# A change to a kernel

A Trainium2 kernel in Tile. Each change is traced through the code before it is run; then its result is given, and at the end why.

## The inputs

From the reference program:

~~~python
D_MODEL = 1024
BATCH = 1
SEQ = 256
DEPTH = 1
GRID_W = 64
CTX_LEN = 256
W_CONV = 1024
CONV_K = 31
W_LRU = 1024
LRU_HEADS = 8
LRU_HEAD_DIM = W_LRU // LRU_HEADS
LRU_CONV_K = 4
LRU_C = 8.0
N_GROUPS = 4
EXPERTS_PER_GROUP = 4
N_EXPERTS = N_GROUPS * EXPERTS_PER_GROUP
TOP_K_IN_GROUP = 2
D_EXPERT = 512
EPS = 1e-6
SPLITS = (W_CONV, 2 * W_CONV, 2 * W_CONV + W_LRU, 2 * W_CONV + 2 * W_LRU, 2 * W_CONV + 2 * W_LRU + D_MODEL)
REC0 = 2 * W_CONV + W_LRU
REC1 = 2 * W_CONV + 2 * W_LRU
IN_COLS = 2 * W_CONV + 2 * W_LRU + 2 * D_MODEL
kernel_name = "hybrid_conformer_rglru_hmoe_prefix_block"
~~~

The reference program's inputs, by name, type and shape:

~~~text
x: float32 [1, 256, 1024]
c: float32 [1, 1024]
ctx: float32 [1, 256, 1024]
c_ctx: float32 [1024]
w_ada: float32 [1, 1024, 6144]
b_ada: float32 [1, 6144]
g_mix: float32 [1, 1024]
w_in: float32 [1, 1024, 6144]
b_in: float32 [1, 6144]
conv_w: float32 [1, 31, 1024]
conv_b: float32 [1, 1024]
ln_g: float32 [1, 1024]
ln_b: float32 [1, 1024]
w_pa: float32 [1, 1024, 1024]
lru_conv_w: float32 [1, 4, 1024]
lru_conv_b: float32 [1, 1024]
w_r_f: float32 [1, 8, 128, 128]
b_r_f: float32 [1, 8, 128]
w_i_f: float32 [1, 8, 128, 128]
b_i_f: float32 [1, 8, 128]
lam_f: float32 [1, 1024]
w_r_b: float32 [1, 8, 128, 128]
b_r_b: float32 [1, 8, 128]
w_i_b: float32 [1, 8, 128, 128]
b_i_b: float32 [1, 8, 128]
lam_b: float32 [1, 1024]
w_pb: float32 [1, 1024, 1024]
w_o: float32 [1, 1024, 1024]
g_ffn: float32 [1, 1024]
w_grp: float32 [1, 1024, 4]
b_grp: float32 [1, 4]
w_er: float32 [1, 1024, 16]
b_er: float32 [1, 16]
w_gate: float32 [1, 16, 1024, 512]
w_up: float32 [1, 16, 1024, 512]
w_down: float32 [1, 16, 512, 1024]
g_final: float32 [1024]
~~~

## The kernel

This version passes the check below. Parts that the changes do not touch are left out, as marked.

~~~python
from contextlib import ExitStack
import concourse.bass as bass
import concourse.tile as tile
from concourse import mybir
from concourse._compat import with_exitstack
F32 = mybir.dt.float32
F32R = mybir.dt.float32r
BF = mybir.dt.bfloat16
I32 = mybir.dt.int32
AF = mybir.ActivationFunctionType
ALU = mybir.AluOpType
AX = mybir.AxisListType
PSUM = bass.MemoryType.PSUM
D = 1024
N = 256
NEXP = 16
FE = 512
EPS = 1e-6
XR0 = 3072
CAP = 64
STATIC = (8, 9, 10, 11)
NB = 15
NT = 7
NR = 4
NE = 8
L1, L2, L3, L4 = 5, 1, 3, 1
RANKS = (2, 4, 0, 8, 6)
LN2 = 0.6931471805599453
LN2_HI = 355.0 / 512.0
@with_exitstack
def hybrid_block(ctx: ExitStack, tc: tile.TileContext, a, out):
    nc = tc.nc
    V, S, P, T = nc.vector, nc.scalar, nc.gpsimd, nc.tensor
    dma, dma2, dma3 = nc.sync.dma_start, nc.scalar.dma_start, nc.gpsimd.dma_start
    in_order = [True]
    def io(ins):
        if in_order[0]:
            tc.keep_in_program_order(ins)
        return ins
    def pool(stack, name, side="left", **kw):
        return stack.enter_context(tc.tile_pool(name=name, bufs=1, side=side, **kw))
    cp = pool(ctx, "const")
    bp = pool(ctx, "big")
    wp = pool(ctx, "weights")
    front = ctx.enter_context(ExitStack())
    fp = pool(front, "front")
    ps = ctx.enter_context(tc.tile_pool(name="ps", bufs=1, space=PSUM))
    def big(shape, dt, name):
        return bp.tile(list(shape), dt, name=name, tag="b8", bufs=NB)
    def tmp(shape, dt=F32, name="t2"):
        return cp.tile(list(shape), dt, name=name, tag="t2", bufs=NT)
    def bank(tag, bufs, shape=(128, 512), dt=F32):
        return ps.tile(list(shape), dt, name=tag, tag=tag, bufs=bufs)
    def accum(i):
        return bank(("acca", "accb")[i % 2], 2)
    def misc(shape=(128, 512), dt=F32):
        return bank("misc", 2, shape, dt)
    def side_bank(shape=(128, 512)):
        return bank("side", 2, shape)
    def raw_tile(shape):
        return wp.tile(list(shape), F32, name="raw", tag="raw", bufs=NR)
    def bcast_rows(ap, n):
        return bass.AP(tensor=ap.tensor, offset=ap.offset, ap=[[0, 128], [1, n]])
    def after(ins, event):
        tc.add_manual_dep(ins.ins, event.ins.name,
                          mybir.DependencyInfo(mybir.DependencyClass.NoSync, mybir.DependencyReason.DATA),
                          reason="prefetch order")
    cc = cp.tile([128, 8, 2], F32, name="cc")
    io(dma(cc[:, :, 0], a["c"][0].rearrange("(p k) -> p k", k=8)))
    io(dma2(cc[:, :, 1], a["c_ctx"].rearrange("(p k) -> p k", k=8)))
    xt = big([128, 2, D], F32, "xt")
    xv = a["x"][0].rearrange("(b p) d -> p b d", p=128)
    io(dma(xt, xv))
    wada = a["w_ada"][0].rearrange("(p k) c -> p k c", k=8)
    jp = tmp([128, 128], I32, name="jp")
    io(P.iota(jp, pattern=[[1, 128]], base=0, channel_multiplier=-1))
    slots0 = cp.tile([128, 129], F32, name="slots0")
    io(P.iota(slots0, pattern=[[1, 129]], base=0, channel_multiplier=0,
           allow_small_or_imprecise_dtypes=True))
    slots = slots0[:, 1:129]
    ident = cp.tile([128, 128], F32, name="ident")
    io(V.tensor_scalar(ident, jp, 0.0, None, op0=ALU.is_equal))
    utri = cp.tile([128, 128], BF, name="utri")
    io(V.tensor_scalar(utri, jp, 0.0, None, op0=ALU.is_gt))
    onesb = cp.tile([128, 128], BF, name="onesb")
    io(V.memset(onesb, 1.0))
    tri4 = cp.tile([128, 4, 4], F32, name="tri4")
    io(V.tensor_tensor(tri4, slots0[:, 0:4, None].to_broadcast([128, 4, 4]),
                       slots0[:, None, 0:4].to_broadcast([128, 4, 4]), op=ALU.is_gt))
    inv = fp.tile([128, 128], F32, name="inv")
    io(V.memset(inv, 1.0 / D))
    bsel = fp.tile([44, 12], F32R, name="bsel")
    io(V.tensor_scalar(bsel, jp[0:44, 0:12], 0.0, None, op0=ALU.is_equal))
    io(V.tensor_scalar(bsel[32:44, :], jp[32:44, 32:44], 0.0, None, op0=ALU.is_equal))
    rsel = fp.tile([128, 4], F32, name="rsel")
    idh = ident.rearrange("p (h i r) -> p h i r", h=2, i=2)
    io(V.tensor_tensor(rsel.rearrange("p (i r) -> p i r", i=2), idh[:, 0, :, 0:2], idh[:, 1, :, 0:2], op=ALU.add))
    bhl = fp.tile([44, 512], F32R, name="bhl")
    io(V.tensor_scalar(bhl, slots0[0:44, 0:1].to_broadcast([44, 512]), 0.0, None, op0=ALU.mult))
    th = cp.tile([128, 8, 2], F32, name="th")
    io(S.activation(th, cc, AF.Tanh, scale=0.5))
    sc = fp.tile([128, 8, 32], F32, name="sc")
    io(V.memset(sc, 0.0))
    io(V.scalar_tensor_tensor(th, th, 1.0, cc, op0=ALU.add, op1=ALU.mult))
    io(V.tensor_scalar(sc[:, :, 0:2], th, 0.5, None, op0=ALU.mult))
    bada = a["b_ada"][0].rearrange("(g j c) -> g j c", j=4, c=512)
    adas = tc.dram_tile([2, 4, 512], F32, name="adas")
    def ada_group(g):
        arow = tmp([128, 512], name="arow")
        brow = tmp([128, 512], name="brow")
        for j in range(4):
            dma(brow[32 * j:32 * j + 1, :], bada[g, j:j + 1])
        pm = misc()
        for k in range(8):
            w = raw_tile([128, 2048])
            dma(w, wada[:, k, 2048 * g:2048 * g + 2048])
            for j in range(4):
                T.matmul(pm[32 * j:32 * j + 1, :], sc[:, k, 0:1], w[:, 512 * j:512 * j + 512],
                         start=(k == 0), stop=(k == 7))
            yield
        for j in range(4):
            o = arow[32 * j:32 * j + 1, :]
            V.tensor_tensor(o, pm[32 * j:32 * j + 1, :], brow[32 * j:32 * j + 1, :], op=ALU.add)
            dma(adas[g - 1, j:j + 1], o)
    side_work = []
    def step():
        while side_work:
            try:
                return next(side_work[0])
            except StopIteration:
                side_work.pop(0)
# ... lines 132 to 134 left out
    rows = big([128, 2, D], F32, "rows")
    VI, NV, small_loads = {}, 0, []
    brows = tmp([12, 512], name="brows")
    rows3 = rows[0:3, 1]
    small_loads.append((rows3[0:1], a["g_mix"]))
    small_loads.append((rows3[1:3], a["b_ada"][0, 0:2048].rearrange("(r c) -> r c", c=D)))
    small_loads.append((brows, a["b_in"][0].rearrange("(r c) -> r c", c=512)))
    for name, ap in (("conv_w", a["conv_w"][0]), ("conv_b", a["conv_b"]), ("ln_g", a["ln_g"]),
                     ("ln_b", a["ln_b"]), ("lcw", a["lru_conv_w"][0]), ("lcb", a["lru_conv_b"]),
                     ("bxr", a["b_in"][:, XR0:XR0 + D]),
# ... lines 145 to 148 left out
                     ("bib", a["b_i_b"].rearrange("l h d -> l (h d)"))):
        n = ap.shape[0]
        VI[name] = NV
        small_loads.append((rows[NV:NV + n, 0], ap))
        NV += n
    def some_small(n):
        for dst, src in small_loads[:n]:
            io(dma(dst, src))
        del small_loads[:n]
    def wload(src):
        raw = raw_tile((128, 4, 512))
        io(dma(raw, src))
        return raw
    for s4 in range(4):
        for i in range(2):
            wsc[s4, i] = big([128, 8, 256], F32, "wsc")
            io(dma(wsc[s4, i], wada[:, :, 1024 * i + 256 * s4:1024 * i + 256 * s4 + 256]))
            some_small(2)
        if s4 % 2:
# ... lines 168 to 170 left out
    def wload(src):
        raw = raw_tile((128, 4, 512))
        io(dma(raw, src))
        return raw
    MAGIC = 0x5F3759DF
    def rsqrt(m, shape, alloc, e=V):
        y = alloc(shape, "rsy")
        t = alloc(shape, "rst")
        h = alloc(shape, "rsh")
        io(e.tensor_scalar(y.bitcast(I32), m.bitcast(I32), 1, None, op0=ALU.logical_shift_right))
        io(e.tensor_scalar(y.bitcast(I32), y.bitcast(I32), -1, MAGIC, op0=ALU.mult, op1=ALU.add))
        io(e.tensor_scalar(h, m, -0.5, None, op0=ALU.mult))
        for _ in range(3):
            io(e.tensor_tensor(t, y, y, op=ALU.mult))
            io(e.tensor_tensor(t, t, h, op=ALU.mult))
            io(e.scalar_tensor_tensor(y, t, 1.5, y, op0=ALU.add, op1=ALU.mult))
        return y
    def row_rstd(ssq, name):
        m = cp.tile([128, 2], F32, name=name)
        io(V.tensor_scalar(m, ssq, EPS, None, op0=ALU.add))
        return rsqrt(m, [128, 2], lambda s, n: cp.tile(s, F32, name=name + n))
    xnT = [big([128, 4, 512], F32, f"xnT{i}") for i in range(2)]
    def norm_scaled(si, src):
        xn = big([128, 2, D], F32, "xn")
        ssq = cp.tile([128, 2], F32, name=f"ssq{si}")
        for b in range(2):
            io(S.activation(xn[:, b], src[:, b], AF.Square, scale=1.0 / 32.0, accum_out=ssq[:, b:b + 1]))
        rs = row_rstd(ssq, f"rm{si}")
        for b in range(2):
            io(S.activation(xn[:, b], src[:, b], AF.Copy, scale=rs[:, b:b + 1]))
        return xn
    def norm_turned(si, xn):
        for b in range(2):
            for h in range(2):
                pt = misc((128, 4, 128))
                for q in range(4):
                    t = 4 * h + q
                    io(T.transpose(pt[:, q, :], xn[:, b, 128 * t:128 * t + 128], ident))
                c0 = 256 * si + 128 * b
                io(V.tensor_copy(xnT[h][:, :, c0:c0 + 128], pt))
    xn_x = norm_scaled(1, xt)
    hxh, hxl = [], []
    for i in range(2):
        hxh.append(big([128, 4, 512], F32R, f"hxh{i}"))
        hxl.append(big([128, 4, 512], F32R, f"hxl{i}"))
    v3 = cp.tile([128, 8, 3], F32, name="v3")
    mod = cp.tile([128, 2, 2, 8], F32, name="mod")
    gsc = cp.tile([128, 2, 8], F32, name="gsc")
    def modulate(rr, c0, ts):
        hxs = {}
        for t in ts:
            hxs[t] = tmp([128, 256], name="hxt")
            io(V.tensor_scalar(hxs[t], xnT[t // 4][:, t % 4, c0:c0 + 256], gsc[:, rr, t:t + 1], mod[:, 0, rr, t:t + 1],
                               op0=ALU.mult, op1=ALU.add))
            io(S.activation(hxh[t // 4][:, t % 4, c0:c0 + 256], hxs[t], AF.Copy))
        for t in ts:
            hi, lo = (x[t // 4][:, t % 4, c0:c0 + 256] for x in (hxh, hxl))
            io((V if rr == 0 else P).tensor_tensor(lo, hxs[t], hi.bitcast(F32), op=ALU.subtract))
    def modulation_sums(s4):
        pm = misc((128, 256))
        for k in range(8):
            for i in range(2):
                r = 64 * (k % 2) + 32 * i
                io(T.matmul(pm[r:r + 32, :], sc[:, k], wsc[s4, i][:, k], start=(k < 2), stop=(k > 5)))
        return pm
    def modulation(s4, pm):
# ... lines 237 to 240 left out
        for q in range(2):
            io(T.matmul(pa[:, q].rearrange("p i r -> p (i r)"), arow[:, 128 * q:128 * q + 128], rsel,
                        start=True, stop=True))
        io(V.tensor_tensor(mod[:, :, :, ts], pa.rearrange("p q i r -> p i r q"),
                        v3[:, ts, 1:3].rearrange("p q i -> p i q")[:, :, None].to_broadcast([128, 2, 2, 2]), op=ALU.add))
        io(V.scalar_tensor_tensor(gsc[:, :, ts], mod[:, 1, :, ts], 1.0,
                               v3[:, None, ts, 0].to_broadcast([128, 2, 2]), op0=ALU.add, op1=ALU.mult))
        modulate(0, 256, (2 * s4, 2 * s4 + 1))
    lo_share = [2]
    def wsplit(raw):
        hi = wp.tile([128, 4, 512], F32R, name="wh", tag="wh", bufs=2)
        lo = wp.tile([128, 4, 512], F32R, name="wl", tag="wl", bufs=2)
        for ks in (slice(0, 2), slice(2, 4)):
            io(S.activation(hi[:, ks], raw[:, ks], AF.Copy))
        n = lo_share[0]
        for e, ks in ((V, slice(0, n)), (P, slice(n, 2)), (P, slice(max(n, 2), 4))):
            if ks.stop > ks.start:
                io(e.tensor_tensor(lo[:, ks], raw[:, ks], hi[:, ks].bitcast(F32), op=ALU.subtract))
        return hi, lo
    def mms(ops, start, stop, w=1):
        first, final = {}, {}
        n = [(i, pr) for i in range(len(ops)) for pr in ((0, 0), (0, 1) if w == 0 else (1, 0))] + \
            [(i, (1, 0) if w == 0 else (0, 1)) for i in range(len(ops))]
        for j, (i, pr) in enumerate(n):
            first.setdefault(id(ops[i][0]), j)
            final[id(ops[i][0])] = j
        for j, (i, pr) in enumerate(n):
            o, l, r = ops[i]
            ins = io(T.matmul(o, l[pr[0]], r[pr[1]], start=start and first[id(o)] == j,
                              stop=stop and final[id(o)] == j))
        return ins
    last = [None]
    def add_bias(o, i):
        io(T.matmul(o, bsel[:, i:i + 1].to_broadcast([44, 128]), bhl, start=True, stop=False))
    def project(act, w, c0, bias=None, split=False, between=None):
        wv = w.rearrange("(k p) c -> p k c", p=128)
        o = [accum(0), accum(1)]
        if bias is not None:
            for b in range(2):
                add_bias(o[b], bias)
        def part(h):
            return wsplit(wload(wv[:, 4 * h:4 * h + 4, c0:c0 + 512]))
        parts = [part(0), part(1)] if between else None
        for h in range(2):
            wh, wl = parts[h] if parts else part(h)
            for bs in ((0,), (1,)) if split and h else ((0, 1),):
                last[0] = mms([(o[b], [x(4 * h + k, b) for x in act], (wh[:, k], wl[:, k]))
                               for k in range(4) for b in bs], start=(h == 0 and bias is None), stop=(h == 1))
# ... lines 289 to 293 left out
    def cm(t):
        return lambda kk, b: t[:, kk, 128 * b:128 * b + 128]
    def to_cm(src):
        pt = misc((128, 4, 128))
        for q in range(4):
            T.transpose(pt[:, q, :], src[:, 128 * q:128 * q + 128], ident)
        return pt
    zpad = []
    def glu_gate(ov, ou):
        ts = []
        for b in range(2):
            ts.append(tmp([128, 512]))
            io(S.activation(ts[b], ov[b], AF.Tanh, scale=0.5))
            io(V.scalar_tensor_tensor(ts[b], ts[b], 1.0, ou[b], op0=ALU.add, op1=ALU.mult))
        return ts
    def glu(h, ts):
        z = big([128, 4, 4, 94], F32, f"zpad{h}")
        P.memset(z[:, :, :, 0:15], 0.0)
        P.memset(z[:, :, :, 79:94], 0.0)
        for b in range(2):
            S.activation(z[:, :, 2 * b:2 * b + 2, 15:79],
                         to_cm(ts[b]).rearrange("p q (r w) -> p q r w", r=2), AF.Copy, scale=0.5)
        zpad.append(z)
        for q in range(4):
            t = 4 * h + q
            S.activation(yc[:, t].rearrange("p (r w) -> p r w", r=4), z[:, q, :, 0:64], AF.Identity,
                         scale=vec("conv_w", t, 0), bias=vec("conv_b", t))
    def glu_products(c0, h, w):
        mms([(og[c0][b], [x(4 * h + k, b) for x in hx], (w[0][:, k], w[1][:, k]))
             for k in range(4) for b in range(2)], start=False, stop=(h == 1))
    pms = modulation_sums(0)
    pv = side_bank((128, 8, 3))
    for t in range(8):
        io(T.transpose(pv[:, t], rows3[:, 128 * t:128 * t + 128], ident[0:3, 0:3]))
    io(V.tensor_copy(v3, pv))
    io(V.tensor_copy(bhl[0:12, :], brows))
    io(V.tensor_tensor(bhl[32:44, :], brows, bhl[0:12, :].bitcast(F32), op=ALU.subtract))
    norm_turned(1, xn_x)
    og = {c0: [accum(0), accum(1)] for c0 in (1024, 0)}
    for c0 in (1024, 0):
        for b in range(2):
# ... lines 335 to 349 left out
    ct = big([128, 2, D], F32, "ct")
    dma(ct, a["ctx"][0].rearrange("(b p) d -> p b d", p=128))
    cn = norm_scaled(0, ct)
    gs = glu_gate(og[1024], og[0])
    def context_rows():
        norm_turned(0, cn)
        for t in range(0, 8, 2):
            modulate(1, 0, (t, t + 1))
    oy0 = project(hx, win, 2048, 4, between=context_rows)
    in_order[0] = False
    lo_share[0] = 1
    pv = side_bank((128, 8, 64))
    for t in range(8):
        T.transpose(pv[:, t, 0:NV], rows[0:NV, 0, 128 * t:128 * t + 128], ident[0:NV, 0:NV])
    vt = cp.tile([128, 8, NV], F32, name="vt")
    S.activation(vt, pv[:, :, 0:NV], AF.Copy)
    def vec(name, t, off=0):
        i = VI[name] + off
        return vt[:, t, i:i + 1]
    yc = big([128, 8, 256], F32, "yc")
    glu(0, gs)
    def c16(name):
        return cp.tile([128, 8, 2], F32, name=name)
    lam = vt[:, :, VI["lam_f"]:VI["lam_f"] + 2]
    mx, ab, ee, ng, gt, sx, n8, p4 = (c16(n) for n in ("mx", "ab", "ee", "ng", "gt", "sx", "n8", "p4"))
    zz, z2, pol = ng, gt, sx
    V.tensor_scalar(mx, lam, -1.0, 0.0, op0=ALU.mult, op1=ALU.max)
    V.scalar_tensor_tensor(ab, mx, 2.0, lam, op0=ALU.mult, op1=ALU.add)
    V.tensor_scalar(ab, ab, 87.0, None, op0=ALU.min)
    V.memset(sx, 1.0)
    V.memset(ng, 0.0)
    for j in range(6, -1, -1):
# ... lines 382 to 384 left out
        V.scalar_tensor_tensor(ng, gt, st_, ng, op0=ALU.mult, op1=ALU.add)
        V.tensor_scalar(gt, gt, 2.0 ** -st_ - 1.0, 1.0, op0=ALU.mult, op1=ALU.add)
        V.tensor_tensor(sx, sx, gt, op=ALU.mult)
# ... lines 388 to 390 left out
        V.tensor_tensor(ee, ee, ab, op=ALU.mult)
        V.tensor_scalar(ee, ee, -1.0 / j, 1.0, op0=ALU.mult, op1=ALU.add)
    V.tensor_tensor(ee, ee, sx, op=ALU.mult)
    V.tensor_scalar(zz, ee, 2.0, None, op0=ALU.add)
    V.reciprocal(zz, zz)
    V.tensor_tensor(zz, zz, ee, op=ALU.mult)
    V.tensor_tensor(z2, zz, zz, op=ALU.mult)
    V.tensor_scalar(pol, z2, 1.0 / 17.0, 1.0 / 15.0, op0=ALU.mult, op1=ALU.add)
    for cf in (13, 11, 9, 7, 5, 3, 1):
        V.tensor_tensor(pol, pol, z2, op=ALU.mult)
        V.tensor_scalar(pol, pol, 1.0 / cf, None, op0=ALU.add)
    V.tensor_tensor(pol, pol, zz, op=ALU.mult)
    V.scalar_tensor_tensor(pol, pol, 2.0, mx, op0=ALU.mult, op1=ALU.add)
    V.tensor_scalar(n8, pol, -8.0, None, op0=ALU.mult)
    V.tensor_scalar(p4, pol, 4.0, None, op0=ALU.mult)
    lnh = c16("lnh")
    V.tensor_scalar(lnh, vt[:, :, VI["ln_g"]:VI["ln_g"] + 2], 0.5, None, op0=ALU.mult)
    wex = (a["w_gate"][0], a["w_up"][0], a["w_down"][0])
    PAT = "b" * (L1 + L2 + L3) + "r" * NR + "hlhl" + "b" * L4
    groups = [("s", 0, 2), ("s", 2, 2)] + [("d", r, 4 if r == 8 else 2) for r in RANKS]
    chunks = []
    for g, (_, _, ne) in enumerate(groups):
        for key, kk in ((0, 8), (1, 8), (2, 4)):
            for h in range(2):
                for i in range(ne):
                    chunks.append((g, key, i, h, kk))
    wt = {}
    nxt = [0, 0]
    eps = []
    def chunk_tile(m):
        nxt[1] += 1
        kind = PAT[(nxt[1] - 1) % len(PAT)]
        if kind == "b":
            return big([128, m, 2048 // m], F32, "ew")
        tag, bufs = {"r": ("raw", NR), "h": ("wh", 2), "l": ("wl", 2)}[kind]
        return wp.tile([128, m, 2048 // m], F32, name="ew", tag=tag, bufs=bufs)
    def load_chunk(p, key, i, h, kk, idx=None):
        m = kk // 2
        t = wt[p, key, i, h] = chunk_tile(m)
        if idx is None:
            src = wex[key][STATIC[groups[p][1] + i]].rearrange("(p k) c -> p k c", k=kk)
            return dma(t, src[:, m * h:m * h + m, :])
        return P.indirect_dma_start(out=t.rearrange("p k c -> p (k c)"), out_offset=None,
                                    in_=wex[key].rearrange("e (r k) c -> (e r) (k c)", k=m),
                                    in_offset=bass.IndirectOffsetOnAxis(ap=idx[:, i, h:h + 1], axis=0))
    def next_items():
        pd = eps[0].tile([128, 2, 2], F32, name="pd", tag="pd", bufs=2)
        wd = eps[0].tile([128, 2, 2], F32, name="wd", tag="wd", bufs=2)
        idx = eps[0].tile([128, 2, 2], I32, name="idx", tag="idx", bufs=2)
        for i in range(2):
            m = eps[0].tile([128, 1], F32, name="im", tag="im", bufs=2)
            sel = eps[0].tile([128, 16], F32, name="isel", tag="isel", bufs=2)
            q = eps[0].tile([128, 2, 16], F32, name="iq", tag="iq", bufs=2)
# ... lines 444 to 447 left out
            V.tensor_scalar(sel, iota16, m, None, op0=ALU.is_equal)
            sb = sel[:, None].to_broadcast([128, 2, 16])
            for src, dst in ((posl, pd), (w16, wd)):
                V.tensor_tensor(q, src, sb, op=ALU.mult)
# ... lines 452 to 457 left out
    def load(n, event=None):
        for c in chunks[nxt[0]:nxt[0] + n]:
            kind, r, ne = groups[c[0]]
            ins = load_chunk(*c, idx=None if kind == "s" else idxd[:, r:r + ne])
            if event is not None:
                after(ins, event)
            nxt[0] += 1
    wr = cp.tile([128, 8, 20], F32, name="wr")
    br20 = cp.tile([128, 20], F32, name="br20")
# ... lines 467 to 535 left out
    def gelu_branch(h, oy=None):
        oy = oy or project(hx, win, 2560, 5)
        for b in range(2):
            q2 = tmp([128, 512])
            S.activation(q2, oy[b], AF.Square)
            P.tensor_scalar(q2, q2, 0.044715, 1.0, op0=ALU.mult, op1=ALU.add)
            V.tensor_tensor(q2, q2, oy[b], op=ALU.mult)
            S.activation(q2, q2, AF.Tanh, scale=0.7978845608028654)
            V.scalar_tensor_tensor(q2, q2, 1.0, oy[b], op0=ALU.add, op1=ALU.mult)
            S.activation(gT[:, 4 * h:4 * h + 4, 128 * b:128 * b + 128], to_cm(q2), AF.Copy, scale=0.5)
    tg = {}
    def gate_branch(i, h):
        if i not in tg:
            tg[i] = big([128, 2, D], F32, f"tga{i}")
        og = project(hx, win, 4096 + 1024 * i + 512 * h, 8 + 2 * i + h)
        for b in range(2):
            S.activation(tg[i][:, b, 512 * h:512 * h + 512], og[b], AF.Tanh, scale=0.5)
# ... lines 553 to 572 left out
    ev_hx = last[0]
    load(L1, ev_hx)
    for t in range(8):
        yo = yc[:, t].rearrange("p (r w) -> p r w", r=4)
# ... lines 577 to 587 left out
        T.matmul(pvr, inv, q2, start=(t == 0), stop=(t == 7))
    lm = tmp([128, 256], name="lm")
    V.tensor_scalar(lm, pvr, EPS, None, op0=ALU.add)
# ... lines 591 to 593 left out
    for t in range(8):
        V.tensor_tensor(yc[:, t], yc[:, t], ly, op=ALU.mult)
        w2 = tmp([128, 256])
        S.activation(w2, yc[:, t], AF.Identity, scale=lnh[:, t, 0:1], bias=lnh[:, t, 1:2])
        t2 = tmp([128, 256])
        S.activation(t2, w2, AF.Tanh)
        V.scalar_tensor_tensor(t2, t2, 1.0, w2, op0=ALU.add, op1=ALU.mult)
        S.activation(ah[:, t], t2, AF.Copy)
        P.tensor_tensor(al[:, t], t2, ah[:, t].bitcast(F32), op=ALU.subtract)
    lo_share[0] = 2
    mg = big([128, 2, D], F32, "mg")
    for h in range(2):
        hs = slice(512 * h, 512 * h + 512)
        ob = project((cm(mh), cm(ml)), a["w_pb"][0], 512 * h)
        for b in range(2):
            V.scalar_tensor_tensor(mg[:, b, hs], tg[1][:, b, hs], 1.0, ob[b], op0=ALU.add, op1=ALU.mult)
    ev_pb = last[0]
    load(L2, ev_pb)
    gh = big([128, 8, 256], F32R, "gh")
    gl = big([128, 8, 256], F32R, "gl")
    for h in range(2):
        hs = slice(512 * h, 512 * h + 512)
        oa = project((cm(ah), cm(al)), a["w_pa"][0], 512 * h)
        for b in range(2):
            t2 = tmp([128, 512])
            V.scalar_tensor_tensor(t2, tg[0][:, b, hs], 1.0, oa[b], op0=ALU.add, op1=ALU.mult)
            V.tensor_tensor(mg[:, b, hs], mg[:, b, hs], t2, op=ALU.add)
            t3 = tmp([128, 4, 128])
            S.activation(t3, to_cm(mg[:, b, hs]), AF.Copy, scale=0.5)
            sl = (slice(None), slice(4 * h, 4 * h + 4), slice(128 * b, 128 * b + 128))
            S.activation(gh[sl], t3, AF.Copy)
            V.tensor_tensor(gl[sl], t3, gh[sl].bitcast(F32), op=ALU.subtract)
    ev_pa = last[0]
    load(L3, ev_pa)
    adv = adas.rearrange("g j c -> (g j c)")
    rw1 = big([128, 2, D], F32, "rw1")
    rw2 = big([128, 2, D], F32, "rw2")
    gt1, gff, sc2, gs = rw1[:, 0], rw1[:, 1], rw2[:, 0], rw2[:, 1]
    for t, ap in ((gt1, adv[0:1024]), (gff, a["g_ffn"][0]), (sc2, adv[2048:3072])):
        after(dma(t, bcast_rows(ap, D)), ev_pb)
    sh8 = cp.tile([128, 8], F32, name="sh8")
    after(dma(sh8, adv[1024:2048].rearrange("(p k) -> p k", k=8)), ev_pb)
    V.scalar_tensor_tensor(sc2, sc2, 1.0, gff, op0=ALU.add, op1=ALU.mult)
    V.tensor_tensor(gs, gt1, sc2, op=ALU.mult)
    shk = tmp([8, 128], name="shk")
    after(dma(shk, adv[1024:2048].rearrange("(k p) -> k p", p=128)), ev_pb)
    psh = side_bank((128, 8))
    T.transpose(psh, shk, ident[0:8, 0:8])
    shT = cp.tile([128, 8], F32, name="shT")
    V.tensor_copy(shT, psh)
    psr = side_bank((128, 20))
    for k in range(8):
        T.matmul(psr, shT[:, k:k + 1].to_broadcast([128, 128]), wr[:, k], start=(k == 0), stop=(k == 7))
    V.tensor_tensor(br20, br20, psr, op=ALU.add)
    ssq2 = cp.tile([128, 2, 2], F32, name="ssq2")
    xs = big([128, 2, D], F32, "xs")
    for b in range(2):
        P.tensor_tensor(xs[:, b], xt[:, b], sc2, op=ALU.mult)
    xsh = big([128, 2, 8, 128], F32R, "xsh")
    xsl = big([128, 2, 8, 128], F32R, "xsl")
    lg20 = cp.tile([128, 2, 20], F32, name="lg20")
    plg = [None, None]
    for h in range(2):
        hs = slice(512 * h, 512 * h + 512)
        oo = project((cm(gh), cm(gl)), a["w_o"][0], 512 * h, split=True)
        for b in range(2):
            t3 = tmp([128, 512])
            V.tensor_tensor(t3, oo[b], gs[:, hs], op=ALU.mult)
            x_ins = V.tensor_tensor(xs[:, b, hs], xs[:, b, hs], t3, op=ALU.add)
            t2 = tmp([128, 512])
            after(V.tensor_tensor(t2, oo[b], gt1[:, hs], op=ALU.mult), x_ins)
            V.tensor_tensor(xt[:, b, hs], xt[:, b, hs], t2, op=ALU.add)
            xsT = tmp([128, 4, 128], name="xsT")
            S.activation(xsT, to_cm(xs[:, b, hs]), AF.Copy)
            S.activation(t2, xt[:, b, hs], AF.Square, scale=1.0 / 32.0, accum_out=ssq2[:, b, h:h + 1])
            if h == 0:
                plg[b] = side_bank((128, 20))
            for k in range(4 * h, 4 * h + 4):
                T.matmul(plg[b], xsT[:, k % 4], wr[:, k], start=(k == 0), stop=(k == 7))
            xk = xs[:, b, hs].rearrange("t (p k) -> t k p", k=8)
            ps_ = slice(64 * h, 64 * h + 64)
            S.activation(xsh[:, b, :, ps_], xk, AF.Copy)
# ... lines 676 to 678 left out
    eps.append(ep)
    load(NR + 4)
    rp = pool(front, "route", side="right")
    C2 = 2 * CAP
    r2s = []
    for b in range(2):
        ms = cp.tile([128, 1], F32, name=f"ms{b}")
        V.scalar_tensor_tensor(ms, ssq2[:, b, 0:1], EPS, ssq2[:, b, 1:2], op0=ALU.add, op1=ALU.add)
        r2s.append(rsqrt(ms, [128, 1], lambda s, n: cp.tile(s, F32, name=f"r2{b}" + n)))
        V.scalar_tensor_tensor(lg20[:, b], plg[b], r2s[b], br20, op0=ALU.mult, op1=ALU.add)
    def small(shape, name, dt=F32):
        return rp.tile([128] + shape, dt, name=name)
    def onehot(dst, at, n):
        m = at.shape[2]
        for b in range(2):
            V.tensor_tensor(dst[:, b].rearrange("t (e s) -> t e s", s=n),
                            slots[:, None, 0:n].to_broadcast([128, m, n]),
                            at[:, b, :, None].to_broadcast([128, m, n]), op=ALU.is_equal)
    def gather(dst, sg, ns, kb):
        pr = side_bank((128, ns))
        for b in range(2):
            T.matmul(pr, r2s[b].to_broadcast([128, 128]), sg[:, b].bitcast(F32), start=(b == 0), stop=(b == 1))
        rb = tmp([128, ns], name="rb")
        V.tensor_copy(rb, pr)
        for k0 in range(0, 8, kb):
            pt = misc((128, kb, ns))
            for k in range(k0, k0 + kb):
                i = 0
                for b in range(2):
                    for src in (xsh, xsl):
                        T.matmul(pt[:, k - k0], src[:, b, k, :], sg[:, b], start=(i == 0), stop=(i == 3))
                        i += 1
            V.tensor_tensor(dst[:, k0:k0 + kb], pt, rb[:, None].to_broadcast([128, kb, ns]), op=ALU.mult)
            for k in range(k0, k0 + kb):
                S.activation(dst[:, k], dst[:, k], AF.Identity, bias=sh8[:, k:k + 1])
    def gathered(*parts):
        sg = tmp([128, 2, 256], F32R, name="sg")
        c = 0
        for at, n in parts:
            onehot(sg[:, :, c:c + n * at.shape[2]], at, n)
            c += n * at.shape[2]
        hg = big([128, 8, 256], F32, "hg")
        gather(hg, sg, 256, 2)
        return sg, hg
# ... lines 723 to 725 left out
    eq = tmp(s4, name="eq")
    V.tensor_tensor(rk, lv[:, :, None].to_broadcast(s4), lv[:, :, :, None].to_broadcast(s4), op=ALU.is_gt)
    V.tensor_tensor(eq, lv[:, :, None].to_broadcast(s4), lv[:, :, :, None].to_broadcast(s4), op=ALU.is_equal)
    V.tensor_tensor(eq, eq, tri4[:, None].to_broadcast(s4), op=ALU.mult)
    V.tensor_tensor(rk, rk, eq, op=ALU.add)
    place = small([10, 4], "place")
    V.tensor_reduce(place, rk, op=ALU.add, axis=AX.X)
# ... lines 733 to 738 left out
    mskb = small([2, 4, 4], "mskb", BF)
    V.tensor_tensor(mskb, goh[:, :, :, None].to_broadcast(e44), two[:, :, 1:5], op=ALU.mult)
    mk16 = mskb.rearrange("t b g e -> t b (g e)")
    pc = side_bank((128, 3, 16))
    T.matmul(pc[:, 0], utri, mk16[:, 0], start=True, stop=True)
    T.matmul(pc[:, 1], onesb, mk16[:, 0], start=True, stop=False)
    T.matmul(pc[:, 1], utri, mk16[:, 1], start=False, stop=True)
    T.matmul(pc[:, 2], onesb, mk16[:, 0], start=True, stop=False)
    T.matmul(pc[:, 2], onesb, mk16[:, 1], start=False, stop=True)
    pos = ep.tile([128, 2, 16], F32, name="pos")
    V.scalar_tensor_tensor(pos, pc[:, 0:2], 1.0, mk16, op0=ALU.add, op1=ALU.mult)
# ... lines 750 to 752 left out
    V.tensor_reduce(gmx, gl4, op=ALU.max, axis=AX.X)
    gd = small([2, 4], "gd")
    V.tensor_tensor(gd, gl4, gmx[:, :, None].to_broadcast([128, 2, 4]), op=ALU.subtract)
    S.activation(gd, gd, AF.Tanh, scale=-0.5)
    V.tensor_scalar(gd, gd, 1.0, None, op0=ALU.add)
    V.reciprocal(gd, gd)
    pg = small([2], "pg")
    V.tensor_reduce(pg, gd, op=ALU.add, axis=AX.X)
    V.tensor_scalar(pg, pg, 2.0, -4.0, op0=ALU.mult, op1=ALU.add)
    V.reciprocal(pg, pg)
    V.tensor_scalar(pg, pg, 0.25, None, op0=ALU.mult)
# ... lines 764 to 768 left out
    V.tensor_reduce(dd, es, op=ALU.add, axis=AX.X)
    S.activation(dd, dd, AF.Tanh, scale=-0.5)
    V.tensor_tensor(sgn, sgn, dd[:, :, :, None].to_broadcast(e44), op=ALU.mult)
    V.tensor_tensor(sgn, two[:, :, 1:5], sgn, op=ALU.subtract)
    gp = small([2, 4], "gp")
    V.tensor_tensor(gp, goh, pg[:, :, None].to_broadcast([128, 2, 4]), op=ALU.mult)
    w16 = ep.tile([128, 2, 16], F32, name="w16")
    V.tensor_tensor(w16.rearrange("t b (g e) -> t b g e", g=4), sgn, gp[:, :, :, None].to_broadcast(e44), op=ALU.mult)
    iota16 = ep.tile([128, 16], F32, name="iota16")
    P.iota(iota16, pattern=[[1, 16]], base=-16, channel_multiplier=0, allow_small_or_imprecise_dtypes=True)
    row0 = ep.tile([128, 2], F32, name="row0")
    P.iota(row0, pattern=[[1, 2]], base=4096, channel_multiplier=2, allow_small_or_imprecise_dtypes=True)
    def rows12(m):
        return m[:, None].to_broadcast([128, 12, 16])
    nd = small([16], "nd")
    V.scalar_tensor_tensor(nd, iota16, -1.0 / 16, pc[:, 2], op0=ALU.mult, op1=ALU.add)
    V.tensor_scalar(nd[:, STATIC[0]:STATIC[0] + 4], iota16[:, STATIC[0]:STATIC[0] + 4], 1.0 / 16, -1.0,
                    op0=ALU.mult, op1=ALU.add)
    gr = tmp([128, 16, 16], name="gr")
    V.tensor_tensor(gr, nd[:, None].to_broadcast([128, 16, 16]), nd[:, :, None].to_broadcast([128, 16, 16]),
                    op=ALU.is_gt)
    rank = small([16], "rank")
    V.tensor_reduce(rank, gr, op=ALU.add, axis=AX.X)
    sel = tmp([128, 12, 16], name="sel")
    V.tensor_tensor(sel, rows12(rank), slots0[:, 0:12, None].to_broadcast([128, 12, 16]), op=ALU.is_equal)
    sq = tmp([128, 2, 12, 16], name="sq")
    V.tensor_tensor(sq[:, 0], sel, rows12(iota16), op=ALU.mult)
    ids = small([12], "ids")
    V.tensor_reduce(ids, sq[:, 0], op=ALU.add, axis=AX.X)
    idxd = ep.tile([128, 12, 2], I32, name="idxd")
    V.scalar_tensor_tensor(idxd, ids[:, :, None].to_broadcast([128, 12, 2]), 256.0,
                           row0[:, None].to_broadcast([128, 12, 2]), op0=ALU.mult, op1=ALU.add)
    posd = ep.tile([128, 2, 14], F32, name="posd")
    wd12 = ep.tile([128, 2, 12], F32, name="wd12")
    selb = sel[:, None].to_broadcast([128, 2, 12, 16])
    for src, dsts in ((pos, ((posd[:, :, 0:2], 0), (posd[:, :, 4:14], 2))), (w16, ((wd12, 0),))):
        V.tensor_tensor(sq, selb, src[:, :, None].to_broadcast([128, 2, 12, 16]), op=ALU.mult)
        for dst, r in dsts:
            V.tensor_reduce(dst, sq[:, :, r:r + dst.shape[2]], op=ALU.add, axis=AX.X)
    V.tensor_scalar(posd[:, :, 2:4], posd[:, :, 0:2], -float(CAP), None, op0=ALU.add)
    done = small([16], "done")
    V.tensor_scalar(done, rank, 2.0, float(CAP), op0=ALU.is_lt, op1=ALU.mult)
    V.tensor_scalar(done, done, float(CAP), None, op0=ALU.add)
    few = small([16], "few")
    for r, d in ((8.0, -float(CAP // 2)), (12.0, float(CAP // 2))):
        V.tensor_scalar(few, rank, r, d, op0=ALU.is_ge, op1=ALU.mult)
        V.tensor_tensor(done, done, few, op=ALU.add)
    rem = ep.tile([128, 16], F32, name="rem")
    V.tensor_tensor(rem, pc[:, 2], done, op=ALU.subtract)
    posl = ep.tile([128, 2, 16], F32, name="posl")
    V.tensor_tensor(posl, pos, done[:, None].to_broadcast([128, 2, 16]), op=ALU.subtract)
    more = small([3, 16], "more")
    for j in range(3):
        V.tensor_scalar(more[:, j], rem, float(CAP * j), None, op0=ALU.is_gt)
    cf = small([1], "cf")
    V.tensor_reduce(cf, more.rearrange("t j e -> t (j e)"), op=ALU.add, axis=AX.X)
    cint = ep.tile([128, 1], I32, name="cint")
    V.tensor_copy(cint, cf)
    front.close()
    gg = big([128, 2, D], F32, "gg")
    dma3(gg[:, 0], bcast_rows(adv[3072:4096], D))
    dma3(gg[:, 1], bcast_rows(a["g_final"], D))
    load(L4)
    def count(i):
        return nc.values_load(cint[0:1, i:i + 1], min_val=0, max_val=N)
    def to_slots(st, sg):
        pst = misc((128, 2, 128))
        for b in range(2):
            T.transpose(pst[:, b, :], sg[:, b].bitcast(F32), ident)
        V.tensor_copy(st, pst)
    def swiglu(t1, ac, g, u, n):
        S.activation(t1[:n], g, AF.Tanh, scale=0.5)
        V.scalar_tensor_tensor(t1[:n], t1[:n], 1.0, g, op0=ALU.add, op1=ALU.mult)
        V.tensor_tensor(ac[:n].rearrange("s k p -> s p k"), t1[:n].rearrange("s (p k) -> s p k", k=4),
                        u.rearrange("s (p k) -> s p k", k=4), op=ALU.mult)
    def scatter(od, st, ws):
        for c in range(2):
            cs = slice(512 * c, 512 * c + 512)
            yv = tmp([128, 512], name="yv")
            yh, yl = (tmp([128, 512], F32R, name=n) for n in ("yh", "yl"))
            V.scalar_tensor_tensor(yv, od[c], ws, gg[:, 0, cs], op0=ALU.mult, op1=ALU.mult)
            S.activation(yh, yv, AF.Copy)
            V.tensor_tensor(yl, yv, yh.bitcast(F32), op=ALU.subtract)
            for b in range(2):
                po = side_bank()
                T.matmul(po, st[:, b, :], yh, start=True, stop=False)
                T.matmul(po, st[:, b, :], yl, start=False, stop=True)
                V.tensor_tensor(xt[:, b, cs], xt[:, b, cs], po, op=ALU.add)
    def up(p, ne, key, sls):
        o = [accum(j) for j in range(len(sls))]
        n = 128 // ne
        for k in range(8):
            for j, sl in enumerate(sls):
                for i in range(ne):
                    T.matmul(o[j][n * i:n * i + n, :], sl(i, k), wt[p, key, i, k // 4][:, k % 4, :],
                             start=(k == 0), stop=(k == 7))
            if k % 4 == 3 and p < 8:
                load(ne)
        return o
    def down(p, ne, at, final=True):
        od = [accum(1), accum(1)]
        n = 128 // ne
        for k in range(4):
            for c in range(2):
                for i in range(ne):
                    T.matmul(od[c][n * i:n * i + n, :], at[:, k, n * i:n * i + n],
                             wt[p, 2, i, k // 2][:, k % 2, 512 * c:512 * c + 512], start=(k == 0), stop=(k == 3))
            if k % 2 and final and p < 8:
                load(ne)
        return od
    def turned(ac, n):
        pt = misc((128, 4, 128))
        for q in range(4):
            T.transpose(pt[:, q, :n], ac[:n, q, :], ident[:n, :n])
        return pt[:, :, :n]
    def slot_weights(sg, w):
        ne = w.shape[2]
        n = 128 // ne
        ws = eps[0].tile([128, 1], F32, name="ws", tag="ws", bufs=3)
        pw = side_bank((128, ne))
        for b in range(2):
            T.matmul(pw, sg[:, b].bitcast(F32), w[:, b], start=(b == 0), stop=(b == 1))
        for i in range(ne):
            V.tensor_copy(ws[n * i:n * i + n], pw[n * i:n * i + n, i:i + 1])
        return ws
    def run(p, ne, sls):
        acs = []
        for og, ou in zip(up(p, ne, 0, sls), up(p, ne, 1, sls)):
            t1, ac = tmp([128, 512], name="t1"), tmp([128, 4, 128], name="ac")
            swiglu(t1, ac, og, ou, 128)
            acs.append(ac)
        return acs
    def finish(p, ne, ac, sg, ws, final=True):
        at = tmp([128, 4, 128], name="at")
        S.activation(at, turned(ac, 128), AF.Copy)
        st = tmp([128, 2, 128], F32R, name="st")
        to_slots(st, sg)
        scatter(down(p, ne, at, final), st, ws)
    def columns(hg, e0, step, n):
        return lambda i, k: hg[:, k, e0 + step * i:e0 + step * i + n]
    def extra_pair():
        pd, wd, idx = next_items()
        sg, hg = gathered((pd, C2))
        s2 = tmp([128, 2, 2, CAP], F32R, name="s2")
        V.tensor_copy(s2, sg.rearrange("t b (i s) -> t b i s", i=2)[:, :, :, 0:CAP].bitcast(F32))
        s2 = s2.rearrange("t b i s -> t b (i s)")
        ws = slot_weights(s2, wd)
        for c in chunks[:12]:
            load_chunk(8, *c[1:], idx=idx)
        finish(8, 2, run(8, 2, [columns(hg, 0, C2, CAP)])[0], s2, ws)
    def group(p, parts):
        kind, r, ne = groups[p]
        w = (wst if kind == "s" else wd12)[:, :, r:r + ne]
        acs = run(p, ne, [columns(hg, c, 128 // ne, 128 // ne) for _, hg, c in parts])
        def rest():
            for j, (sg, _, c) in enumerate(parts):
                sl = sg[:, :, c:c + 128]
                finish(p, ne, acs[j], sl, slot_weights(sl, w), j == len(parts) - 1)
        return rest
    wst = w16[:, :, STATIC[0]:STATIC[0] + 4]
# ... lines 929 to 933 left out
    made = {"s": qs}
    def parts_of(p):
        kind, r, _ = groups[p]
        key, c = slot_of[kind, r]
        if key not in made:
            made[key] = gathered(*places[key])
        return [(*made[key], x) for x in ((0, C2) if (kind, r) == ("d", 0) else (c,))]
    parts = parts_of(0)
    for p in range(len(groups)):
        then = group(p, parts)
        if p + 1 < len(groups):
            parts = parts_of(p + 1)
        then()
    with tc.If(count(0) > 0):
        extra_pair()
        with tc.If(count(0) > 2):
            extra_pair()
            with tc.If(count(0) > 4):
                extra_pair()
                with tc.If(count(0) > 6):
                    extra_pair()
    ssq3 = cp.tile([128, 2, 2], F32, name="ssq3")
    for b in range(2):
        for h in range(2):
            t2 = tmp([128, 512])
            S.activation(t2, xt[:, b, 512 * h:512 * h + 512], AF.Square, scale=1.0 / 32.0,
                         accum_out=ssq3[:, b, h:h + 1])
    ms3 = cp.tile([128, 2], F32, name="ms3")
    V.tensor_tensor(ms3, ssq3[:, :, 0], ssq3[:, :, 1], op=ALU.add)
    r3 = row_rstd(ms3, "r3")
    ov_ = out[0].rearrange("(b p) d -> p b d", p=128)
    for b in range(2):
        for h in range(2):
            hs = slice(512 * h, 512 * h + 512)
            t2 = tmp([128, 512])
            V.scalar_tensor_tensor(t2, xt[:, b, hs], r3[:, b:b + 1], gg[:, 1, hs], op0=ALU.mult, op1=ALU.mult)
            (dma if h else dma2)(ov_[:, b, hs], t2)
_INS = ["x", "c", "ctx", "c_ctx", "w_ada", "b_ada", "g_mix", "w_in", "b_in", "conv_w", "conv_b", "ln_g", "ln_b",
        "w_pa", "lru_conv_w", "lru_conv_b", "w_r_f", "b_r_f", "w_i_f", "b_i_f", "lam_f", "w_r_b", "b_r_b",
        "w_i_b", "b_i_b", "lam_b", "w_pb", "w_o", "g_ffn", "w_grp", "b_grp", "w_er", "b_er", "w_gate", "w_up",
        "w_down", "g_final"]
def kernel(**inputs):
    import numpy as _np
    import concourse.bacc as _bacc
    from concourse.bass_utils import run_bass_kernel_spmd as _run
    nc = _bacc.Bacc("TRN2", target_bir_lowering=False, num_devices=1)
    arrays, aps = {}, {}
    for name in _INS:
        v = _np.ascontiguousarray(inputs[name])
        arrays[f"in_{name}_dram"] = v
        aps[name] = nc.dram_tensor(f"in_{name}_dram", v.shape, mybir.dt.from_np(v.dtype), kind="ExternalInput").ap()
    out = nc.dram_tensor("out_0_dram", (1, N, D), F32, kind="ExternalOutput").ap()
    with tile.TileContext(nc, schedule_with_timeline_sim=True) as tc:
        hybrid_block(tc, aps, out)
    r = _run(nc, [arrays], core_ids=[0])
    return r.results[0]["out_0_dram"]
~~~

## The check

Each version is built for the chip and then run in the instruction-level simulator with its race detector on. The run must end, and the outputs must be finite and agree with the reference within bounds. A version can fail by a data race, a semaphore race, a deadlock, NaN or inf, wrong values, a read of memory that it has not written, or a refusal by the build. The simulator fills memory that was never written with NaN and refuses most reads of bytes that still belong to an earlier tile. Tile gives a tile its slot at its first write; tiles of one tag take their slots in the order in which the code first writes them, while other ready work may be reordered; a deadlock over slots is found when the kernel is built.

## Change 1, to the kernel above

~~~diff
--- before.py
+++ after.py
@@ -20,10 +20,10 @@
 CAP = 64
 STATIC = (8, 9, 10, 11)
 NB = 15
-NT = 7
+NT = 6
 NR = 4
 NE = 8
-L1, L2, L3, L4 = 5, 1, 3, 1
+L1, L2, L3, L4 = 5, 1, 3, 2
 RANKS = (2, 4, 0, 8, 6)
 LN2 = 0.6931471805599453
 LN2_HI = 355.0 / 512.0
@@ -65,7 +65,7 @@
         tc.add_manual_dep(ins.ins, event.ins.name,
                           mybir.DependencyInfo(mybir.DependencyClass.NoSync, mybir.DependencyReason.DATA),
                           reason="prefetch order")
-    cc = cp.tile([128, 8, 2], F32, name="cc")
+    cc = fp.tile([128, 8, 2], F32, name="cc")
     io(dma(cc[:, :, 0], a["c"][0].rearrange("(p k) -> p k", k=8)))
     io(dma2(cc[:, :, 1], a["c_ctx"].rearrange("(p k) -> p k", k=8)))
     xt = big([128, 2, D], F32, "xt")
@@ -95,9 +95,9 @@
     rsel = fp.tile([128, 4], F32, name="rsel")
     idh = ident.rearrange("p (h i r) -> p h i r", h=2, i=2)
     io(V.tensor_tensor(rsel.rearrange("p (i r) -> p i r", i=2), idh[:, 0, :, 0:2], idh[:, 1, :, 0:2], op=ALU.add))
-    bhl = fp.tile([44, 512], F32R, name="bhl")
+    bhl = tmp([44, 512], F32R, name="bhl")
     io(V.tensor_scalar(bhl, slots0[0:44, 0:1].to_broadcast([44, 512]), 0.0, None, op0=ALU.mult))
-    th = cp.tile([128, 8, 2], F32, name="th")
+    th = fp.tile([128, 8, 2], F32, name="th")
     io(S.activation(th, cc, AF.Tanh, scale=0.5))
     sc = fp.tile([128, 8, 32], F32, name="sc")
     io(V.memset(sc, 0.0))
@@ -213,9 +213,9 @@
     for i in range(2):
         hxh.append(big([128, 4, 512], F32R, f"hxh{i}"))
         hxl.append(big([128, 4, 512], F32R, f"hxl{i}"))
-    v3 = cp.tile([128, 8, 3], F32, name="v3")
-    mod = cp.tile([128, 2, 2, 8], F32, name="mod")
-    gsc = cp.tile([128, 2, 8], F32, name="gsc")
+    v3 = fp.tile([128, 8, 3], F32, name="v3")
+    mod = fp.tile([128, 2, 2, 8], F32, name="mod")
+    gsc = fp.tile([128, 2, 8], F32, name="gsc")
     def modulate(rr, c0, ts):
         hxs = {}
         for t in ts:
@@ -361,7 +361,7 @@
     pv = side_bank((128, 8, 64))
     for t in range(8):
         T.transpose(pv[:, t, 0:NV], rows[0:NV, 0, 128 * t:128 * t + 128], ident[0:NV, 0:NV])
-    vt = cp.tile([128, 8, NV], F32, name="vt")
+    vt = fp.tile([128, 8, NV], F32, name="vt")
     S.activation(vt, pv[:, :, 0:NV], AF.Copy)
     def vec(name, t, off=0):
         i = VI[name] + off
@@ -369,7 +369,7 @@
     yc = big([128, 8, 256], F32, "yc")
     glu(0, gs)
     def c16(name):
-        return cp.tile([128, 8, 2], F32, name=name)
+        return fp.tile([128, 8, 2], F32, name=name)
     lam = vt[:, :, VI["lam_f"]:VI["lam_f"] + 2]
     mx, ab, ee, ng, gt, sx, n8, p4 = (c16(n) for n in ("mx", "ab", "ee", "ng", "gt", "sx", "n8", "p4"))
     zz, z2, pol = ng, gt, sx
@@ -631,6 +631,8 @@
     gt1, gff, sc2, gs = rw1[:, 0], rw1[:, 1], rw2[:, 0], rw2[:, 1]
     for t, ap in ((gt1, adv[0:1024]), (gff, a["g_ffn"][0]), (sc2, adv[2048:3072])):
         after(dma(t, bcast_rows(ap, D)), ev_pb)
+    gt2 = cp.tile([128, D], F32, name="gt2")
+    after(dma(gt2, bcast_rows(adv[3072:4096], D)), ev_pb)
     sh8 = cp.tile([128, 8], F32, name="sh8")
     after(dma(sh8, adv[1024:2048].rearrange("(p k) -> p k", k=8)), ev_pb)
     V.scalar_tensor_tensor(sc2, sc2, 1.0, gff, op0=ALU.add, op1=ALU.mult)
@@ -825,9 +827,6 @@
     cint = ep.tile([128, 1], I32, name="cint")
     V.tensor_copy(cint, cf)
     front.close()
-    gg = big([128, 2, D], F32, "gg")
-    dma3(gg[:, 0], bcast_rows(adv[3072:4096], D))
-    dma3(gg[:, 1], bcast_rows(a["g_final"], D))
     load(L4)
     def count(i):
         return nc.values_load(cint[0:1, i:i + 1], min_val=0, max_val=N)
@@ -846,7 +845,7 @@
             cs = slice(512 * c, 512 * c + 512)
             yv = tmp([128, 512], name="yv")
             yh, yl = (tmp([128, 512], F32R, name=n) for n in ("yh", "yl"))
-            V.scalar_tensor_tensor(yv, od[c], ws, gg[:, 0, cs], op0=ALU.mult, op1=ALU.mult)
+            V.scalar_tensor_tensor(yv, od[c], ws, gt2[:, cs], op0=ALU.mult, op1=ALU.mult)
             S.activation(yh, yv, AF.Copy)
             V.tensor_tensor(yl, yv, yh.bitcast(F32), op=ALU.subtract)
             for b in range(2):
@@ -913,6 +912,7 @@
         V.tensor_copy(s2, sg.rearrange("t b (i s) -> t b i s", i=2)[:, :, :, 0:CAP].bitcast(F32))
         s2 = s2.rearrange("t b i s -> t b (i s)")
         ws = slot_weights(s2, wd)
+        nxt[1] = L1 + L2 + L3
         for c in chunks[:12]:
             load_chunk(8, *c[1:], idx=idx)
         finish(8, 2, run(8, 2, [columns(hg, 0, C2, CAP)])[0], s2, ws)
@@ -941,9 +941,17 @@
     parts = parts_of(0)
     for p in range(len(groups)):
         then = group(p, parts)
-        if p + 1 < len(groups):
+        if p + 1 == len(groups):
+            gfin = big([128, D], F32, "gfin")
+            dma(gfin, bcast_rows(a["g_final"], D))
+        if p + 1 == len(groups):
+            then()
+        elif len(parts) == 1:
             parts = parts_of(p + 1)
-        then()
+            then()
+        else:
+            then()
+            parts = parts_of(p + 1)
     with tc.If(count(0) > 0):
         extra_pair()
         with tc.If(count(0) > 2):
@@ -966,7 +974,7 @@
         for h in range(2):
             hs = slice(512 * h, 512 * h + 512)
             t2 = tmp([128, 512])
-            V.scalar_tensor_tensor(t2, xt[:, b, hs], r3[:, b:b + 1], gg[:, 1, hs], op0=ALU.mult, op1=ALU.mult)
+            V.scalar_tensor_tensor(t2, xt[:, b, hs], r3[:, b:b + 1], gfin[:, hs], op0=ALU.mult, op1=ALU.mult)
             (dma if h else dma2)(ov_[:, b, hs], t2)
 _INS = ["x", "c", "ctx", "c_ctx", "w_ada", "b_ada", "g_mix", "w_in", "b_in", "conv_w", "conv_b", "ln_g", "ln_b",
         "w_pa", "lru_conv_w", "lru_conv_b", "w_r_f", "b_r_f", "w_i_f", "b_i_f", "lam_f", "w_r_b", "b_r_b",
~~~

### Trace

1. The hunks, in order.
- `NT` 7→6 is the slot count of tag `t2`, and `L4` 1→2 makes `PAT` 19 long instead of 18.
- `cc`, `th`, `v3`, `mod`, `gsc`, `vt` and all `c16` tiles move from `cp` to `fp`.
- `bhl` moves from `fp` to tag `t2`.
- `gt2` (4096 B, `cp`) is loaded from `adv[3072:4096]`, and `gg` (one `b8` slot) is removed. `scatter` reads `gt2[:, cs]`.
- `extra_pair` sets `nxt[1] = L1 + L2 + L3`.
- The last loop loads `gfin` (`b8`) and reorders `parts_of` and `then`. The final product reads `gfin[:, hs]`.

2. Space while `front` is open. `gt2` adds 4096 B to `cp`. One fewer `t2` slot saves 2048 B, because the largest `t2` tiles, such as `sg` [128, 2, 256] in 4-byte elements, are 2048 B. `bhl` leaving `fp` saves 2048 B. The moved tiles are subtracted from one pool and added to the other. The sum is 4096 − 2048 − 2048 = 0. After `front.close()` the left side is smaller by the moved tiles less 2048 B (`gt2` less the `t2` slot). No new space is asked for.

3. Is a moved tile read after `front.close()`? `cc` and `th` feed `sc` only. `v3`, `mod` and `gsc` serve `modulation` and `modulate`, whose last call is in `context_rows`. In the printed lines `vt` is read by `vec`, `lam` and `lnh`; `lnh` is last read at `S.activation(w2, ...)`, before `load(L2, ev_pb)`. `n8` and `p4` belong to the recurrence, whose lines are partly left out but which feeds `mh`/`ml`, consumed by the `w_pb` projection. All of these precede the close. No printed reader follows it.

4. `bhl` in `t2`. Its first write is the zeroing `tensor_scalar` over all 44 rows, so rows 12 to 31 are defined, and rows 0:12 and 32:44 are overwritten from `brows`. The matmul in `add_bias` reads an F32R tile as before. The new element is lifetime: it holds one slot of six until the last `add_bias`, which leaves five for others, against seven before.

5. Can those five run out in the front? First writes in printed code: `jp` (freed after `bsel`), `bhl`, `brows` (freed after the two `bhl` writes). `modulate` takes two `hxt`, each freed by its subtract. `glu_gate` takes two tiles, held across `context_rows`. At that point: `bhl` 1, `gs` 2, `hxt` 2, a total of 5. The next `hxt` pair waits for the earlier pair, whose readers need no further slot. The `arow` of `ada_group` is first written only after its eight steps, and its inputs are already held. `gelu_branch` needs one or two tiles that free themselves through `to_cm`. The recurrence's own temporaries are in left-out lines, so their peak cannot be counted; no printed line shows a cycle.

6. After `ev_hx` every `hx` projection has been issued, so `bhl` has no later reader and six slots serve the rest. The layer norm needs `lm` and few others at once; the `w_o` loop needs `t3`, `t2`, `xsT`, each freed by its own readers. Routing holds `sel` and `sq` with one or two more.

7. Is `adv[3072:4096]` written before the earlier read? Flat 3072:4096 is `adas[1, 2:4]`. `ada_group(2)` writes all four `adas[g - 1, j:j + 1]` in one loop after its last `yield`, and the existing load of `adv[2048:3072]` (`adas[1, 0:2]`) at the same place needs that same loop. Tile then orders the read after the writes by its tracked dependencies. The bytes equal what `gg[:, 0]` held, so `scatter`'s operand has the same values and a [128, 512] shape.

8. The prefetch ring. Chunks loaded before the groups: 5+1+3+8+2 = 19, the new `PAT` length. Chunk 19 takes `PAT[0]`, the kind of chunk 0. In group 0, `up` at `k == 3` has used chunks 0 and 1 and loads 19 and 20 into their kinds. With `ne` 4 the loads are four after four used. In the two-part group `down` loads only when `final`, after the last reader of those chunks. The ring stays matched to the end of the 96 chunks.

9. Do 15 `b8` slots hold? In the groups: `xt`, `xsh`, `xsl` are 3, ring "b" chunks 9+2 = 11, sum 14, leaving one for `hg`. A new `hg` is first written in `parts_of(p + 1)`, after `run` of group p has issued the last read of the old `hg` when that key is finished. So the waiting write depends on matmuls whose weights are already loaded or come from earlier loads. Before, it was 3 + `gg` + 10 = 14 as well. This relies on keys covering consecutive groups; `places` and `slot_of` are left out.

10. `t2` in the groups. For the group with two parts (`("d", 0)`): `sg`, `t1`, `ac`, `t1`, `ac` make 5. In the first `finish`: `sg`, both `ac`, `at`, `st` make 5; `ac` 0 frees after `turned` and `at` after `down`, so `sg`, `ac` 1, `st`, `yv`, `yh`, `yl` make 6. For c = 1, `yv` waits for the first `yv`'s subtract and `yh` for the `po` matmuls, both able to run. A seventh holder would have been the next `sg`; the new `else` branch places `then()` before `parts_of` exactly there. In a one-part group: old `sg`, new `sg`, `st`, `yv`, `yh`, `yl` make 6, after `at` is freed. The gather's `rb` comes earlier, with `sg`, `ac`, `sg`, `rb` at 4. No cycle.

11. Loop logic. For p = 6 only `then()` runs, and no `parts_of(7)` occurs. In both other branches `parts` is set before the next `group`; `then` closes over the list passed to `group`, not the rebound outer name. The values are unchanged.

12. `gfin`. It is written after group 6's `run`; by then the ring has no more loads and earlier "b" chunks are free, as are `xsh` and `xsl` after the last gather. It is read after the `If` blocks, outside any of them, with the DMA traced unconditionally before them. Shape [128, 1024] matches `hs` slices.

13. `extra_pair` with the reset: 12 chunks start at `PAT[9]`: `rrrr`, `hlhl`, `bb`, then wrap to `bb`. That is raw 4 of 4, wh 2 of 2, wl 2 of 2 and four `b8`. With `xt`, `gfin`, `hg`, `xsh`, `xsl` the total is 9 of 15. Does a stale `nxt[1]` matter elsewhere? `load` in `up` and `down` is barred by `p < 8`, so no. For `t2`: `sg` frees after the copy to `s2`, then `s2`, `t1`, `ac`, `at`, `st` stay within six.

14. Weighing. No printed line reads unwritten or stale bytes, and the counts close at exactly 15 and 6. The riskiest new access is `bhl` living in `t2` through unseen recurrence lines; in the groups the closing line is the `else` branch with `then()` first. The forecast is a pass; if it fails, a slot deadlock in the front at build is the likeliest form.

Verdict before the run: it passes the check (chance of passing: 76 in 100).

### Result

The version deadlocked.

~~~text
DeadlockException: Deadlock detected!
Tile hg_4587 (needed by I-4548, BassTileConditionalBlock from kernel.py::955) is waiting for a slot of tag 'b8' of pool 'big' (bufs=15); only 4 of that tag's slots are held (by gfin_4468, xsh_2755, xsl_2756, xt_73), but this control-flow block can't start until as many are free as its body uses.
If the tiles on a line above must be live at the same time, raise bufs= for their tag or give some of them another tag.
  line 994, in kernel: with tile.TileContext(nc, schedule_with_timeline_sim=True) as tc:
~~~

## Trying a fix

The outermost `tc.If(count(0) > 0)` cannot start. `gfin`, `xsh`, `xsl` and `xt` hold 4 of 15 `b8` slots, so 11 are free, and the body is counted as using more. One `extra_pair` needs only `hg` and four "b" chunks at once, but four nested pairs write 20 `b8` tiles. The passing kernel also held four, but its `gg` was read inside the body, by `scatter`. `gfin` is written before the block and read only after it. Likely the body is planned over every slot not held by a tile that it touches: 15 − 3 = 12, against 11. The early `gfin` load sets it off. A repair must keep `gfin` from spanning the block; loading it afterwards does so without new space. No other printed `b8` or `t2` tile spans it unread.

~~~diff
--- before.py
+++ after.py
@@ -943,7 +943,4 @@
         then = group(p, parts)
         if p + 1 == len(groups):
-            gfin = big([128, D], F32, "gfin")
-            dma(gfin, bcast_rows(a["g_final"], D))
-        if p + 1 == len(groups):
             then()
         elif len(parts) == 1:
@@ -961,4 +958,6 @@
                 with tc.If(count(0) > 6):
                     extra_pair()
+    gfin = big([128, D], F32, "gfin")
+    dma(gfin, bcast_rows(a["g_final"], D))
     ssq3 = cp.tile([128, 2, 2], F32, name="ssq3")
     for b in range(2):
~~~

With `gfin` first written after the blocks, only `xt`, `xsh` and `xsl` hold `b8` slots at the outer If, so 12 are free, and the body touches all three. `gfin` then takes a slot that the blocks have given back, and its load still precedes the final products that read it. The main risk is that the body is counted at more than 12, or that a fault in `t2` was hidden. A pass is the likelier end. Chance of passing: 85 in 100.

The patched version passed the check.

The run confirms that ending the hold of `gfin` across the blocks cures the deadlock; the patched version was not run on a chip. The body then started with 12 slots free, so its 20 first writes reuse slots. How Tile plans the body stays an inference, since no run printed its count. The patch gives up loading `g_final` before the conditional blocks and keeps the rest of the change. The try's "must" was too strict: the message also names another tag as a repair, and a tile of another tag holds no `b8` slot.

## Why change 1 failed

The rule that decides is that Tile takes a conditional block as one unit: its slots of a tag, up to every slot not held by a tile that it touches, must be free together before it starts, and a tile that it does not touch and that is released only after the block can never make room for it. Before the change, the final gain shared its tile with the gain that the scatter reads, which likely kept that slot out of the body's plan.

On a chip. The build stops while the instructions are being ordered, so no program exists and nothing reaches a chip.

The trace in hindsight. Step 12 noted the decisive fact, "It is read after the `If` blocks, outside any of them", and took it as harmless. It also called `xsh` and `xsl` free after the last gather, although `extra_pair` gathers from them inside the block; step 13 counts them as live.

Step 13 then closed with "the total is 9 of 15". Five named tiles plus four chunks is indeed 9, but that is the live set of one pair. It assumed that a conditional block takes slots tile by tile, like unrolled code, and did not ask what the four nested calls may use together.

A comparison of the tiles live across the block with the tiles touched inside it would have raised the question.

Step 14's claim that "the counts close at exactly 15 and 6" left out what the block needs in `b8`. It also named the front as the likeliest place for a slot deadlock, which came at the outermost `If` block. The patched version passed, so no second fault showed.

To carry over. When a tile is written before a Tile `If` block, not touched in its body and released only after it, count its slot against all that the block's body can use in that tag, nested blocks included, since the block starts only when as many are free together as its body first writes, up to every slot not held by a tile that it touches. The live set of one call in the body need not be that count.
